# A change to a kernel

A Trainium2 kernel in Tile. Each change is traced through the code before it is run; then its result is given, and at the end why.

## The inputs

From the reference program:

~~~python
D_MODEL = 2048
BATCH = 1
SEQ = 256
DEPTH = 2
GRID_W = 64
HEAD_DIM = 128
N_MIX_HEADS = 12
N_KV_HEADS = 4
N_MEM_HEADS = 4
N_MEM = 256
NA_WIN_H = 8
NA_WIN_W = 16
Q_BLOCK = 128
D_FF = 4 * D_MODEL
ROPE_THETA = 10000.0
EPS = 1e-6
N_MIXERS = 2
N_A_LAYERS = (DEPTH + 1) // N_MIXERS
N_B_LAYERS = DEPTH // N_MIXERS
MIX_WIDTH = N_MIX_HEADS * HEAD_DIM
KV_WIDTH = N_KV_HEADS * HEAD_DIM
MEM_WIDTH = N_MEM_HEADS * HEAD_DIM
A_IN_WIDTH = 3 * MIX_WIDTH + MEM_WIDTH
B_IN_WIDTH = MIX_WIDTH + 2 * KV_WIDTH + MEM_WIDTH
CAT_WIDTH = MIX_WIDTH + MEM_WIDTH
kernel_name = "hybrid_natten_axialgqa_encoder"
_drawn_inputs = setup_inputs
def setup_inputs(seed: int = 0) -> dict:
    key = jax.random.key(seed)
    ks = jax.random.split(key, 16)
    f32 = jnp.float32
    def dense(k, shape, fan_in):
        return jax.random.normal(k, shape, f32) * (fan_in ** -0.5)
    def gain(k, shape):
        return 1.0 + 0.02 * jax.random.normal(k, shape, f32)
    return {
        "x": jax.random.normal(ks[0], (BATCH, SEQ, D_MODEL), f32),
        "mem": jax.random.normal(ks[1], (BATCH, N_MEM, D_MODEL), f32),
        "mem_norm": gain(ks[2], (D_MODEL,)),
        "attn_norm": gain(ks[3], (DEPTH, D_MODEL)),
        "mlp_norm": gain(ks[4], (DEPTH, D_MODEL)),
        "a_w_in": dense(ks[5], (N_A_LAYERS, D_MODEL, A_IN_WIDTH), D_MODEL),
        "a_rpb": 0.1 * jax.random.normal(ks[6], (N_A_LAYERS, N_MIX_HEADS, 2 * NA_WIN_H - 1, 2 * NA_WIN_W - 1), f32),
        "b_w_in": dense(ks[7], (N_B_LAYERS, D_MODEL, B_IN_WIDTH), D_MODEL),
        "b_q_norm": gain(ks[8], (N_B_LAYERS, HEAD_DIM)),
        "b_k_norm": gain(ks[9], (N_B_LAYERS, HEAD_DIM)),
        "w_mem_kv": dense(ks[10], (DEPTH, D_MODEL, 2 * MEM_WIDTH), D_MODEL),
        "w_o": dense(ks[11], (DEPTH, CAT_WIDTH, D_MODEL), CAT_WIDTH),
        "w_up": dense(ks[12], (DEPTH, D_MODEL, D_FF), D_MODEL),
        "w_down": dense(ks[13], (DEPTH, D_FF, D_MODEL), D_FF),
        "final_norm": gain(ks[14], (D_MODEL,)),
    }
def setup_inputs(seed=0):
    import zlib
    import numpy as np
    out = dict(_drawn_inputs(seed))
    spreads = {}
    factors = {'mem_norm': 8.0,
     'attn_norm': 7.34,
     'a_rpb': 3.061,
     'b_q_norm': 8.0,
     'b_k_norm': 8.0,
     'final_norm': 2.789}
    for name, (base, spread) in spreads.items():
        noise = np.random.default_rng([zlib.crc32(name.encode()), seed]).standard_normal(out[name].shape)
        drawn = base * np.exp(spread * noise) if base else spread * noise
        out[name] = __import__('jax').numpy.asarray(drawn.astype(out[name].dtype))
    for name, factor in factors.items():
        out[name] = (out[name] * factor).astype(out[name].dtype)
    return out
~~~

## The kernel

This version passes the check below. Parts that the changes do not touch are left out, as marked.

~~~python
import math
from contextlib import ExitStack, nullcontext
import numpy as np
import concourse.bass as bass
import concourse.tile as tile
from concourse import mybir
from concourse._compat import with_exitstack
F32 = mybir.dt.float32
F32R = mybir.dt.float32r
BF16 = mybir.dt.bfloat16
AF = mybir.ActivationFunctionType
ALU = mybir.AluOpType
AX = mybir.AxisListType
P = 128
D = 2048
SEQ = 256
NT = SEQ // P
KT = D // P
DFF = 8192
HD = 128
NH = 12
NKV = 4
NMH = 4
GRID_W = 64
WIN_H, WIN_W = 8, 16
ROWS = SEQ // GRID_W
THETA = 10000.0
EPS = 1e-6
SCALE = HD**-0.5
CH = 2048
HALF = CH // 2
# ... lines 32 to 40 stand in the diff
LAST_COPY_AT = 32
U_AT = 96
STILL_AT = 64
ENTRY_AT = 192
LONGER = {"hi": 128, "lo": 128}
COPY_AT = 384
MASKED = -1e30
C_COS = 0
C_SIN = C_COS + NT * HD
C_QN = C_SIN + NT * HD
C_KN = C_QN + HD
C_END = C_KN + HD
XW = KT * SEQ
GAINS = 5 * KT
G_MEM, G_A0, G_A1, G_M0, G_M1 = range(5)
NEAR = 160
STEP = SEQ - NEAR
class Work:
    def __init__(self, kind, src, acts, first, begins, last, start, done):
        self.kind, self.src, self.acts = kind, src, acts
        self.first, self.begins, self.last, self.start, self.done = first, begins, last, start, done
        self.early = self.behind = self.last_block = False
class Shifted:
    def __init__(self, room):
        self.room = room
    def __getitem__(self, key):
        _, k, s = key
        at = k * 512 + (s.start or 0)
        if k == KT - 1:
            at = k * 512 + (0 if s.start else SEQ + LAST_AT // 4)
        return self.room[:, at : at + SEQ]
class Plain:
    def __init__(self, shifted, last):
        self.shifted, self.last = shifted, last
    def __getitem__(self, key):
        _, k, s = key
        return self.shifted[key] if s.start or k < KT - 1 else self.last
class Near:
    def __init__(self, x):
        self.x = x
    def part(self, n):
        return self.x[:, n * SEQ : (n + 1) * SEQ]
    def out(self, ps):
        return ps
class Far:
    def __init__(self, x, head):
        self.x, self.head = x, head
    def part(self, n):
        return self.x[:, n, :, self.head, :]
    def out(self, ps):
        return ps.rearrange("p (c j) -> p c j", j=32)
class Entered:
    def __init__(self, room):
        self.rest = room[:, STILL_AT // 4 :][:, : HALF - P]
        self.first = room[:, (STILL_AT + ENTRY_AT) // 4 + HALF - P :][:, :P]
# ... lines 96 to 101 stand in the diff
        self.ahead = ahead[0], 8, *ahead[1:]
@with_exitstack
def encoder_kernel(ctx: ExitStack, tc: tile.TileContext, t: dict, out: bass.AP):
    nc = tc.nc
    pools = {}
    def opened(name, side="left", space=None, bufs=1):
        kw = {"space": space} if space else {}
        manager = tc.tile_pool(name=name, bufs=bufs, side=side, reuse_waits="tile", **kw)
        pools[name] = manager, manager.__enter__()
        return pools[name][1]
    def closed(*names):
# ... lines 113 to 115 left out
    keep = opened("keep")
    small = opened("small", bufs=3)
    dram = opened("dram", space=bass.MemoryType.DRAM)
    class at:
        pass
    def open_sums(layer=1, banks=4):
        at.banks = banks
# ... lines 123 to 125 left out
        at.ring = opened("ring")
        at.cat = opened("cat")
        for pool in (at.ring, at.cat):
            pool.tile([P, 64], F32, tag="pad", name="pad")
    def open_work():
        at.work = opened("work", side="right", bufs=2)
# ... lines 132 to 134 left out
    first = const.tile([P, GAINS + NT * D], F32, name="first")
    gains, mem0 = first[:, :GAINS], first[:, GAINS:]
    h = mem0.rearrange("p (a b) -> p a b", a=NT)
    raws = [at.ring.tile([P, CH], F32, tag="raw", bufs=3, name=f"raw{c}") for c in range(FIRST_CHUNKS)]
    def load_mem(j):
        s = slice(GAINS + j * 512 if j else 0, GAINS + (j + 1) * 512)
        nc.sync.dma_start(first[:, s], t["mem_rest"][j - 1] if j else t["mem_first"])
    for q in range(4):
        s = slice(q * 512, (q + 1) * 512)
# ... lines 144 to 149 left out
    for c, src in ((FIRST_CHUNKS, t["w_km0"][3]), (FIRST_CHUNKS + 1, t["w_vm0"][0])):
        soon[c] = at.work.tile([P, CH], F32, tag="l4", name="raw_l4")
        for part in (slice(0, HALF), slice(HALF, CH)) if c == FIRST_CHUNKS else (slice(0, CH),):
# ... lines 153 to 161 left out
    for _ in range(10):
        nc.tensor.matmul(idle, ones, ones, start=True, stop=True)
    def gain(which, k):
        return gains[:, which * KT + k : which * KT + k + 1]
    box: dict = {"layer": 0}
    plan: list = []
# ... lines 168 to 170 left out
    def halves_of(w):
        tiles = {}
        def load():
            tiles["raw"] = loaded(w.src, "U")
        def prep_early(hf):
            if w.early == "ring":
                tiles[hf] = new_half(w.kind)
                box["early", hf] = split(*tiles[hf], tiles["raw"][:, hf * HALF : (hf + 1) * HALF])
            else:
                tiles[hf] = half_of_side(tiles["raw"], hf, MOVING_AT)
        def prep(hf):
            if hf == 0:
                n = plan.index(w)
                if n in soon:
                    tiles["raw"] = soon.pop(n)
                else:
                    tiles["raw"] = at.ring.tile([P, CH], F32, tag="raw", bufs=3, name="raw")
                    box["load"] = nc.sync.dma_start(tiles["raw"], w.src)
            src = tiles["raw"][:, hf * HALF : (hf + 1) * HALF]
            if w.behind and hf == 1:
                tiles[hf] = new_half(w.kind)
                past(lambda: box.update(behind=split(*tiles[hf], src)),
                     box["cat" if w.last_block else "pT", NH - 2])
            elif plan[plan.index(w) - 1].last_block:
                tiles[hf] = new_half(w.kind)
                past(lambda: split(*tiles[hf], src), (box["added"], box["added"]) if hf else box["cat", NH - 1])
            elif w.behind and w.last_block and box["layer"]:
                tiles[hf] = new_half(w.kind)
                last = box["scaled", 2 * 4 + 1]
                past(lambda: split(*tiles[hf], src), (last, last))
            elif w.kind == "S" and hf == 0 and plan[plan.index(w) - 1].kind == "M":
                tiles[hf] = entered_half(src)
            else:
                tiles[hf] = new_half(w.kind)
                box["weights"] = split(*tiles[hf], src)
        def run(hf):
            if hf == 0:
                w.start(w)
            hi, lo = tiles.pop(hf)
            if w.kind == "S":
                s_products(w, hf * (KT // 2), KT // 2, hi, lo)
            else:
                if w.behind and w.last_block:
                    late_products(w, hf, hi, lo)
                    return
                if w.behind and hf == 1:
# ... lines 217 to 236 left out
        behind = plan[plan.index(w) - 1].last_block
# ... lines 238 to 255 left out
    def new_half(kind):
        s = slice(STILL_AT // 4, STILL_AT // 4 + HALF) if kind == "S" else slice(0, HALF)
        return tuple(at.ring.tile([P, HALF + n], F32R, tag=x, bufs=4, name=x)[:, s] for x, n in LONGER.items())
# ... lines 259 to 266 left out
    def later(n, fn, *args):
        pending.append((state["tick"] + n, fn, args))
# ... lines 269 to 276 left out
    def m_products(w, k0, nk, i, hi, lo, begins, ends, keep_order=False, part=(0, 512),
                   bank=None):
        acts = w.acts
        ps = w.ps[i if bank is None else bank][:, part[0] : part[1]]
        for j in range(nk):
# ... lines 282 to 284 left out
            first = nc.tensor.matmul(ps, ah, hi[:, s], start=st, stop=False)
# ... lines 286 to 292 left out
    def products(ps, acts, k0, nk, hi, lo, keep_order=False, first=None):
        for j in range(nk):
            k = k0 + j
            s = slice(j * P, (j + 1) * P)
            parts = [(hi, slice(0, SEQ)), (hi, slice(SEQ, 512)), (lo, slice(0, SEQ))]
            if k == KT - 1:
                parts[:2] = parts[1::-1]
            elif j == 0 and isinstance(lo, Entered):
                parts = parts[2:] + parts[:2]
# ... lines 302 to 307 left out
    def begin():
        box["memT"] = at.cat.tile([P, KT, 512], F32R, tag="cat", name="memT")
        tiles = {}
# ... lines 311 to 353 left out
    def add_s(src, acts, done, place=None):
# ... lines 355 to 363 left out
    def add_ms(blocks, acts, order, banks=None):
        ps = {}
        for n, (b, c) in enumerate(order):
            begins = all(o[0] != b for o in order[:n])
# ... lines 368 to 375 left out
    def split(dst_hi, dst_lo, src):
        first = nc.scalar.activation(dst_hi, src, AF.Copy)
        return first, nc.vector.tensor_tensor(dst_lo, src, dst_hi.bitcast(F32), op=ALU.subtract)
# ... lines 379 to 394 left out
    def split_pair(dst, src, which, k, by_quarters=False):
# ... lines 396 to 400 left out
        first = nc.scalar.activation(hi, src, AF.Copy, scale=g)
        return first, nc.vector.scalar_tensor_tensor(lo, src, g, hi.bitcast(F32), op0=ALU.mult, op1=ALU.subtract)
# ... lines 403 to 409 left out
    def summed(ps, name, row, factor=1.0):
        s = at.work.tile([P, SEQ], F32, tag="sum_s", name=f"{name}_s")
        nc.vector.scalar_tensor_tensor(s, ps, factor, row, op0=ALU.mult, op1=ALU.mult)
# ... lines 413 to 417 left out
        nc.vector.tensor_reduce(nm, src, axis=AX.X, op=ALU.max, negate=True)
# ... lines 419 to 426 left out
        return at.att.tile([P, NT, 512], F32, tag="two", bufs=1, name=name)
    def attend_near(qT, kT, bias):
# ... lines 429 to 437 left out
        room = at.work.tile([P, NT * SEQ], F32, tag="sc", bufs=3, name="sc")
# ... lines 439 to 481 left out
    def turned_near(room):
        blocks = at.work.tile([P, NT * SEQ], F32, tag="sc", bufs=3, name="sc_t")
        own = room[:, : NT * (NEAR + 32)].rearrange("p (k x) -> p k x", k=NT)[:, :, :P]
# ... lines 485 to 514 left out
    def attend3(pT, v, head, cat):
# ... lines 516 to 518 left out
        ps = av[:, :SEQ].rearrange("p (a c) -> p a c", a=4) if by_quarters else av[:, :SEQ]
        for k in range(NT):
            if near:
                ps = av.rearrange("p (n q) -> p n q", n=2)[:, :, k * STEP :][:, :, :NEAR]
                p2 = pT[:, :, 64 - 32 * k :][:, :, : 2 * NEAR].rearrange("p n (g x) -> p n g x", x=64)[:, :, :, :32]
# ... lines 524 to 532 left out
        hi, lo, src = cat[:, head, :SEQ], cat[:, head, SEQ:], av[:, :SEQ]
# ... lines 534 to 542 left out
    def attention(jobs, at, gap=1, steps=(0, 1, 3, 4), rest=0):
# ... lines 544 to 569 left out
    def wide(name, at=0):
        room = keep.tile([P, KT * 512 + P], F32R, tag="wide", name=name)
        return room[:, at // 4 : at // 4 + KT * 512].rearrange("p (a b) -> p a b", b=512)
    def shifted(name):
        return Shifted(keep.tile([P, KT * 512 + P], F32R, tag="wide", name=name))
    def keys(name):
        return at.work.tile([P, NMH, 512], F32R, tag="keys", bufs=1, name=name)
    def values(tag, name, bufs=None):
        return at.work.tile([P, 2, NT, 512], F32R, tag=tag, bufs=bufs, name=name)
# ... lines 579 to 679 left out
    def a_q_done(hd):
        def f(w):
            q = at.work.tile([P, 512], F32R, tag="b_y", name="qT")
            s = summed(w.ps, "q", box["x_row"], SCALE)
            split(q[:, :SEQ], q[:, SEQ:], s)
            box["q", hd] = q
        return f
    def a_k_done(hd):
        def f(w):
            k = at.work.tile([P, 512], F32R, tag="b_y2", name="kT")
            s = summed(w.ps, "k", box["x_row"])
            split(k[:, :SEQ], k[:, SEQ:], s)
# ... lines 692 to 695 left out
    def a_qm_done(hd):
        def f(w):
            if hd == 0:
                box["cat"] = at.cat.tile([P, KT, 512], F32R, tag="cat", name="cat0")
            q = at.work.tile([P, 512], F32R, tag="b_y", name="qmT")
            s = summed(w.ps, "qm", box["x_row"], SCALE)
            split(q[:, :SEQ], q[:, SEQ:], s)
# ... lines 703 to 711 left out
    def sum_squares(which, i, nb):
        sq = at.side.tile([P, 512], BF16, tag="junk", bufs=1, name="sq")
        nc.scalar.activation(sq, h[:, i, nb * 512 : (nb + 1) * 512], AF.Square,
                             accum_out=ssq[which][:, i, nb : nb + 1])
    def mean_square(which, n, name):
        s = small.tile([P, NT], F32, tag="ss0", name="ss_t")
        nc.vector.tensor_reduce(s, ssq[which][:, :, :n], axis=AX.X, op=ALU.add)
        v = keep.tile([P, NT], F32, tag=name, name=name)
        nc.vector.tensor_scalar(v, s, 1.0 / (n * 512), EPS, op0=ALU.mult, op1=ALU.add)
# ... lines 721 to 725 left out
    def o_done(layer, nb):
        which = 2 * layer
        def guard():
            box["near"] = mean_square(which, GUARD, "near")
            box["scale"] = keep.tile([P, NT], F32, tag="scale", name="scale")
            nc.gpsimd.tensor_tensor(box["scale"], box["near"], mhalf[:, :NT], op=ALU.pow)
            box["hT"] = shifted(f"hT{layer}")
        def begun():
            y = at.side.tile([P, NT, 512], F32, tag="T", bufs=2, name="h_s")
            for i in range(NT):
                nc.scalar.activation(y[:, i, :], h[:, i, D - 512 :], AF.Copy, scale=box["scale"][:, i : i + 1])
            box["begun"] = y
        def scaled(b):
            if b < 2:
                box["room", b] = at.side.tile([P, 2, 1024], F32, tag="b", bufs=3, name="h_t")
                y = box["room", b][:, 0]
            else:
                y = at.side.tile([P, 1024], F32, tag="T", bufs=2, name="h_s")
            for i in range(NT):
                nc.scalar.activation(y[:, i * 512 : (i + 1) * 512], h[:, i, b * 512 : (b + 1) * 512], AF.Copy,
                                     scale=box["scale"][:, i : i + 1])
            box["raw", b] = far_blocks(lambda i: y[:, i * 512 : (i + 1) * 512], (box["room", b % 2][:, 1], y))
        def landed(b):
            arrived(box["hT"], box["raw", b], b * 4, (G_M0, G_M1)[layer])
        def inv():
            v = mean_square(which, 4, "full")
            box["inv"] = keep.tile([P, NT], F32, tag="inv", name="inv")
            nc.vector.reciprocal(v, v)
            nc.vector.tensor_tensor(box["inv"], v, box["near"], op=ALU.mult)
            box["ninv"] = keep.tile([P, NT], F32, tag="ninv", name="ninv")
            nc.vector.tensor_scalar(box["ninv"], box["inv"], -1.0, None, op0=ALU.mult)
        def f(w):
            if nb == 0:
                closed("work")
                at.side = opened("side", side="right")
            def add():
                for i in range(NT):
                    hs = h[:, i, nb * 512 : (nb + 1) * 512]
                    added = nc.vector.tensor_tensor(hs, w.ps[i], hs, op=ALU.add)
                if nb == 0:
                    box["added"] = added
            def squares():
                for i in range(NT):
                    sum_squares(which, i, nb)
            if nb < 3:
                add()
                squares()
            if nb == GUARD - 1:
                later(1, guard)
                for n, fn, *args in ((2, scaled, 0), (3, scaled, 1), (4, scaled, 2), (4, landed, 0), (5, landed, 1),
                                     (7, landed, 2), (7, begun)):
                    later(n, lambda fn=fn, args=args: past(lambda: fn(*args), box["weights"]))
            if nb == 3:
                y = box["begun"]
                for i in range(NT):
                    box["summed"] = nc.vector.scalar_tensor_tensor(y[:, i, :], w.ps[i], box["scale"][:, i : i + 1],
                                                                   y[:, i, :], op0=ALU.mult, op1=ALU.add)
                box["ready"] = transposed(box["hT"], lambda i, k: y[:, i, k % 4 * P : (k % 4 + 1) * P],
                                          list(range(12, KT)), (G_M0, G_M1)[layer])
                later(8, past, add)
                later(10, past, squares)
                later(12, past, inv)
        return f
    def add_o(layer):
        first, second, third, late = 3, 0, 1, 2
        for n in (0, 2):
            if n:
                order = [(b, c) for b in range(2) for c in range(4)]
            else:
                order = [(b, c) for b in range(2) for c in (first, second)]
                order += [(b, c) for c in (third, late) for b in range(2)]
            add_ms([([t[f"w_o{layer}"][nb * 4 + c] for c in range(4)], o_done(layer, nb)) for nb in (n, n + 1)],
                   parts_of("cat"), order)
            if layer and n == 0:
# ... lines 800 to 808 stand in the diff
        raw = at.side.tile([P, CH], F32, tag=tag, bufs=3 if tag == "b" else 2, name=f"raw_{tag}")
        nc.sync.dma_start(raw, src)
        return raw
    def up_grains(layer, m):
        own = {}
        lead = m < LEAD
        def load():
            own["raw"] = loaded(t[f"w_up{layer}"][m], "U")
        def prep(hf):
            with tc.issue_after(box["summed"].ins) if m in (1, 2) else nullcontext():
                prepared(hf)
        def prepared(hf):
            half = 2 * m + hf
            if lead and (half in (2, 4) or half > 4 and half % 3 == 2):
                if half < 5:
                    room = at.side.tile([P, 2, HALF], F32R, tag="b", bufs=3, name="u_b")
                    own[hf] = room[:, 0], room[:, 1]
                else:
                    s = slice(U_AT // 4, U_AT // 4 + HALF)
                    own[hf] = tuple(at.mlp.tile([P, CH], F32R, tag=x, name=f"u_{x}")[:, s] for x in ("th", "tl"))
                box["splits"].append(split(*own[hf], own["raw"][:, hf * HALF : (hf + 1) * HALF]))
            else:
                own[hf] = half_of_side(own["raw"], hf)
            if not lead and hf == 0:
                room = at.side.tile([P, 256], F32R, tag="junk", bufs=1, name="u_0")
                own["first"] = room[:, COPY_AT // 4 :][:, :P]
                nc.scalar.activation(own["first"], own["raw"][:, :P], AF.Copy)
        def run(hf):
            if m == hf == 0:
                closed("cat", "ring")
                at.mlp = opened("mlp")
                box["z"] = [at.mlp.tile([P, 4, 512], F32, tag=f"z{q}", name=f"z{q}") for q in range(2)]
                box["z_set"] = set()
                last = at.mlp.tile([P, 14 * P], F32R, tag="a", bufs=6, name="hT_l")[:, LAST_COPY_AT // 4 :][:, :SEQ]
                nc.scalar.activation(last, box["hT"][:, KT - 1, :SEQ].bitcast(F32), AF.Copy)
                box["hT0"] = Plain(box["hT"], last)
            if hf == 0:
                if lead:
                    own["ps"] = at.acc.tile([P, 512], F32, tag="acc", name="ps_u")[:, :SEQ]
                else:
                    own["ps"] = sum_of("up")[:, :SEQ]
            with tc.issue_after(box["late"].ins) if m == hf == 0 else nullcontext():
                products(own["ps"], box["hT0" if lead else "hT"], hf * (KT // 2), KT // 2, *own.pop(hf),
                         keep_order=not lead, first=own.pop("first", None))
        def after():
            squared(layer, m, own["ps"])
        soon = (8, 8, 3) if m == 1 else SOONER
        return [Grain(lambda: run(0), None, load, None, lambda: prep(0), soon),
                Grain(lambda: run(1), after, None, None, lambda: prep(1), SOONER)]
    def squared(layer, m, ps):
        e = m % 2
        if e == 0:
            box["c"] = at.mlp.tile([P, 8, P], F32, tag="c", bufs=2, name="c")
# ... lines 862 to 868 left out
        if pair >= max(STEPPED):
            a = at.mlp.tile([P, 2, 4, P], F32R, tag="a", bufs=6, name="a_p")
            split(a[:, 0], a[:, 1], c[:, :4])
        else:
            nc.vector.tensor_tensor(c[:, 4, :], c[:, 0, :], c[:, 2, :], op=ALU.subtract)
            nc.vector.tensor_tensor(c[:, 5:7, :], c[:, 0:8:4, :], c[:, None, 1, :].to_broadcast([P, 2, P]), op=ALU.add)
            box["made"] = nc.vector.tensor_tensor(c[:, 7, :], c[:, 3, :], c[:, 6, :], op=ALU.subtract)
            a = at.mlp.tile([P, 2, 7, P], F32R, tag="a", bufs=6, name="a_s")
            split(a[:, 0], a[:, 1], c[:, 1:])
            if pair >= min(STEPPED):
                n = pair - min(STEPPED)
                if n == 0:
                    box["a_0"] = at.mlp.tile([P, max(STEPPED) - min(STEPPED), 2, P], F32R, tag="a", bufs=6, name="a_0")
                split(box["a_0"][:, n, 0], box["a_0"][:, n, 1], c[:, 0])
        box["a", pair] = a
        if m == UPS - 1 and layer == 1:
            later(2, load_gf)
    def left_of(k, i):
        pair, block = min(STEPPED) + k // 2, k % 2 * 2 + i
        a = box["a", pair]
        if pair < max(STEPPED):
            if block == 0:
                return tuple(box["a_0"][:, pair - min(STEPPED), b, :] for b in range(2))
            block -= 1
        return tuple(a[:, b, block, :] for b in range(2))
# ... lines 894 to 899 stand in the diff
                              t[f"w_pair{layer}"][j * 2 + q])
        def behind(fn, far=4):
            return (lambda: past(fn, box["splits"][-far])) if n < 2 else fn
# ... lines 903 to 921 stand in the diff
            if n == 0 and which == "first":
                open_strassen(layer)
            hi, lo = own.pop(which)
            a = box["a", j]
            for name, ai, bi in products:
                if begins:
                    sum_of(name)
                ps, s = box["ps"][name], slice(bi * 512, (bi + 1) * 512)
                ins = nc.tensor.matmul(ps, a[:, 0, ai, :], hi[:, s], start=begins, stop=False)
                pin(ins)
                nc.tensor.matmul(ps, a[:, 0, ai, :], lo[:, s], start=False, stop=False)
                nc.tensor.matmul(ps, a[:, 1, ai, :], hi[:, s], start=False, stop=ends)
        def after(products):
            if ends:
                for name, _, _ in products:
                    taken(q, name)
        def after_second():
            after(SECOND)
            if ends:
# ... lines 941 to 954 stand in the diff
            box["unused"].add(x)
    def sum_of(name):
        if name in box["unused"]:
            box["unused"].remove(name)
        else:
            box["ps"][name] = at.sums.tile([P, 512], F32, tag=name, name="ps_u" if name == "up" else name)
        return box["ps"][name]
    def columns_of(i, q, b):
        return h[:, i, q * 1024 + b * 512 : q * 1024 + (b + 1) * 512]
    def add_scaled(hs, src, factor):
        nc.vector.scalar_tensor_tensor(hs, src, factor, hs, op0=ALU.mult, op1=ALU.add)
    def taken(q, name):
        ps, inv = box["ps"][name], box["inv"]
        if name in DIRECT:
            i, b = DIRECT[name]
            add_scaled(columns_of(i, q, b), ps, inv[:, i : i + 1])
            return
        z = box["z"][q][:, SHARED.index(name), :]
        if q in box["z_set"]:
            nc.vector.tensor_tensor(z, ps, z, op=ALU.add)
        else:
            nc.scalar.activation(z, ps, AF.Copy)
    DIRECT = {"p2": (1, 0), "p3": (1, 1), "p4": (0, 0)}
    SHARED = ("p1", "p5", "p6", "p7")
    def folded(q, gap):
        z1, z5, z6, z7 = (box["z"][q][:, n, :] for n in range(4))
        inv, ninv = box["inv"], box["ninv"]
        def add(d, x, y, op=ALU.add):
            return lambda: nc.vector.tensor_tensor(d, x, y, op=op)
# ... lines 984 to 990 stand in the diff
    def plain_grains(layer, nb, at_chunk):
        last = layer == 1 and nb == REST[-1]
        w = Work("M", None, left_of, 0, True, True, None, finish if last else down_done(layer, nb))
# ... lines 994 to 1009 stand in the diff
            if last:
                w.ps.append(at.acc.tile([P, 512], F32, tag="acc", name="ps_m"))
        def run(n):
            if last:
                return
            c, hf, k0, nk = PIECES[n]
            if n == 0:
                begin()
            for i in range(NT):
                m_products(w, k0, nk, i, *own[c, hf], n == 0, n == len(PIECES) - 1)
        def after():
# ... lines 1021 to 1024 left out
            for i, bank, part in ((0, 0, (0, 512)), (1, 1, (0, 256)), (1, 2, (256, 512))):
                for n, (c, hf, k0, nk) in enumerate(PIECES):
                    m_products(w, k0, nk, i, *own[c, hf], n == 0, n == len(PIECES) - 1, keep_order=True, part=part,
                               bank=bank)
                w.done(w, i, bank, *part)
        return [Grain(lambda n=n: run(n), after if n == len(PIECES) - 1 else None,
                      (lambda c=c: load(c)) if hf == 0 else None, None, lambda c=c, hf=hf: prep(c, hf), SOON)
                for n, (c, hf, _, _) in enumerate(PIECES)]
    SOON, SOONER = (8, 5, 4), (8, 8, 4)
    STEPS = steps_of_runs()
    def add_mlp(layer):
        for m in range(LEAD):
            plan.extend(up_grains(layer, m))
# ... lines 1038 to 1047 stand in the diff
        box["gf"] = keep.tile([P, D], F32, tag="wide", name="gf")
        nc.sync.dma_start(box["gf"], bass.AP(tensor=t["gf"].tensor, offset=t["gf"].offset, ap=[[0, P], [1, D]]))
    def times_gf(nb):
        s = slice(nb * 512, (nb + 1) * 512)
        for i in range(NT):
# ... lines 1053 to 1060 stand in the diff
                later(1, times_gf, nb)
                return
            n = REST.index(nb)
            if n == 0:
                box["nT"] = wide("nT1", 480)
            def turn():
                if n == 1:
                    both = at.mlp.tile([P, 2, 1024], F32, tag=f"z{1 - RUNS[-1][0]}", name="n_z")
                    room = both[:, 0], both[:, 1]
                else:
                    room = [at.side.tile([P, 1024], F32, tag="T", bufs=2, name="n_t") for _ in range(2)]
                box["raw", nb] = far_blocks(lambda i: h[:, i, nb * 512 : (nb + 1) * 512], room)
            def come():
                arrived(box["nT"], box["raw", nb], nb * 4, G_A1)
            if n < 2:
                later(1, turn)
                later(3, come)
            elif n == 2:
                later(2, lambda: past(turn, box["rest"]))
                later(7, lambda: past(come, box["early", 1]))
            else:
                later(2, lambda: past(turn, box["early", 0]))
                later(5, lambda: past(come, box["weights"]))
                closed("mlp")
                open_ring()
                def norm():
                    box["rstd"] = keep.tile([P, NT], F32, name="rstd1")
                    v = mean_square(1, 4, "full")
                    nc.gpsimd.tensor_tensor(box["rstd"], v, mhalf[:, :NT], op=ALU.pow)
                later(2, norm)
        return f
    def finish(w, i, bank, begin, end):
        def mean(src, before):
            m = small.tile([P, 1], F32, tag="rs_v", name="fin_v")
            nc.vector.scalar_tensor_tensor(m, src, 1.0 / D, before, op0=ALU.mult, op1=ALU.add)
            return m
        x, y = D - 512 + begin, D - 512 + end
        hs = h[:, i, x:y]
        nc.vector.scalar_tensor_tensor(hs, w.ps[bank][:, begin:end], box["inv"][:, i : i + 1], hs,
                                       op0=ALU.mult, op1=ALU.add)
        if begin:
            m = small.tile([P, 1], F32, tag="rs_v", name="fin_v")
            sq = at.side.tile([P, 3, 512], F32, tag="T", bufs=2, name="sq_t")[:, 0, : end - begin]
            nc.vector.tensor_tensor_reduce(sq, hs, hs, 1.0 / D, box["mean"], ALU.mult, ALU.add, m)
        else:
            q = small.tile([P, 1], F32, tag="ss0", name="ss_f")
            sq = at.side.tile([P, 512], BF16, tag="junk", bufs=1, name="sq")
            nc.scalar.activation(sq[:, begin:end], hs, AF.Square, accum_out=q)
        if begin == 0:
            s = small.tile([P, 1], F32, tag="rs_r", name="ss_t")
            nc.vector.tensor_reduce(s, ssq[3][:, i, :3], axis=AX.X, op=ALU.add)
            v = small.tile([P, 1], F32, tag="rs_v", name="fin_v")
            nc.vector.tensor_scalar(v, s, 1.0 / D, EPS, op0=ALU.mult, op1=ALU.add)
            box["mean"] = v
            m = box["mean"] = mean(q, box["mean"])
        if end < 512:
            nc.vector.tensor_tensor(hs, hs, box["gf"][:, x:y], op=ALU.mult)
# ... lines 1118 to 1120 left out
        nc.vector.scalar_tensor_tensor(hs, hs, r, box["gf"][:, x:y], op0=ALU.mult, op1=ALU.mult)
        nc.scalar.activation(h[:, i, :512], h[:, i, :512], AF.Copy, scale=r)
        nc.vector.tensor_scalar(h[:, i, 512:x], h[:, i, 512:x], r, None, op0=ALU.mult)
        for eng, a, b in ((nc.sync, x, D), (nc.scalar, 0, 512), (nc.sync, 512, x)):
# ... lines 1125 to 1143 left out
    def rope_load():
        box["cst"] = at.work.tile([P, C_END], F32, tag="l4", name="cst")
        pin(nc.sync.dma_start(box["cst"], t["cst"]))
        later(4, rope_tables, "k", C_KN)
    def heads_T(src, nh, dst):
        for a in range(0, nh, 2):
# ... lines 1150 to 1154 left out
            split(dst[:, a : a + 2, :SEQ], dst[:, a : a + 2, SEQ:], pt)
    def room_of_head(name):
        return at.work.tile([P, 1024], F32, tag="pT", bufs=3, name=name)
    def keys_far(src, dst):
        far_blocks(lambda i: src[i], (room_of_head("h_b"), dst[:, 1].bitcast(F32).rearrange("p c k j -> p (c k j)")))
    def keys_split(dst):
        hi, lo = (dst[:, n].rearrange("p c k j -> p (c k j)") for n in range(2))
        split(hi, lo, lo.bitcast(F32))
    def queries_far(src):
        box["q_raw"] = far_blocks(lambda i: src[i], (room_of_head("h_b"), room_of_head("h_r")))
    def queries_split(dst):
        hi, lo = (dst[:, :, n * SEQ : (n + 1) * SEQ].rearrange("p k (c j) -> p k c j", j=32) for n in range(2))
        split(hi, lo, box["q_raw"].rearrange("p t a k j -> p k (t a) j"))
# ... lines 1168 to 1183 left out
    def normed_heads(w, wait=False):
        cg, sg = box["rope"]
        outs = []
        def turned_by(y, y2, o, i):
# ... lines 1188 to 1191 left out
            for a in range(2):
                for b in range(2):
                    nc.vector.tensor_tensor(y2v[:, :, a, b, :], yv[:, :, a, 1 - b, :],
                                            sv[:, None, a, b, :].to_broadcast([P, 4, 32]), op=ALU.mult)
            nc.vector.tensor_tensor(o, o, y2, op=ALU.add)
        for i in range(NT):
# ... lines 1198 to 1205 left out
            for j in range(4):
                nc.scalar.activation(y[:, j, :], w.ps[i][:, j * HD : (j + 1) * HD], AF.Copy, scale=r[:, j : j + 1])
# ... lines 1208 to 1215 left out
    def b_k_done(w):
        outs = normed_heads(w)
        box["kT"] = at.work.tile([P, 2, NT * 4, NKV, 32], F32R, tag="keys", bufs=1, name="kT1")
        later(4, keys_far, outs, box["kT"])
        later(6, keys_split, box["kT"])
        later(3, rope_tables, "q", C_QN, SCALE)
# ... lines 1222 to 1224 left out
    def b_q_done(blk):
        def f(w):
            outs = normed_heads(w, blk == 2)
            qT = at.work.tile([P, 4, 512], F32R, tag="l4", name="qT1")
            if blk == 0:
                later(1, queries_far, outs)
                later(3, queries_split, qT)
            elif blk in (2,):
                later(1, queries_aside, outs)
                later(1, queries_beside, qT)
            else:
                later(1, heads_T, outs, 4, qT)
# ... lines 1237 to 1245 left out
    def b_qm_done(w):
# ... lines 1247 to 1249 left out
        for i in range(NT):
            y = at.work.tile([P, 4, HD], F32, tag="b_y", name="b_ym").rearrange("p a b -> p (a b)")
            nc.scalar.activation(y, w.ps[i], AF.Copy, scale=rs[:, i : i + 1])
            outs.append(y)
        qT = at.work.tile([P, 4, 512], F32R, tag="l4", name="qmT1")
        box["cat"] = at.cat.tile([P, KT, 512], F32R, tag="cat", name="cat1")
        later(1, queries_far, outs)
        later(3, queries_split, qT)
        attention([(qT[:, j, :], box["km"][:, j, :], None, head_of(box["vm"], j), NH + j, box["cat"])
                   for j in range(NMH)], 3, 2)
    def blocks(nb):
        return [t["w_b"][nb * 4 + c] for c in range(4)]
    def to_work():
        closed("side")
# ... lines 1264 to 1266 left out
        later(1, rope_load)
    add_ms([(blocks(5), b_qm_done), (blocks(3), b_k_done)], parts_of("nT"),
           [(b, REST[c]) for b, c in ((0, 0), (0, 1), (0, 2), (1, 0), (0, 3), (1, 1), (1, 2), (1, 3))])
    for w in plan[-8:-5]:
        w.early = True
    plan[-7].early, plan[-6].early = "ring", "last"
# ... lines 1273 to 1277 left out
    for j in range(8):
        later(min(3 + j, 9), mem_squares, j)
    later(2, lambda: pin(nc.sync.dma_start(ident, t["ident"])))
    later(10, mem_stats)
    later(21, x_load)
    for j in range(8):
        later(24 + j, x_norm, j)
    later(25, x_stats)
# ... lines 1286 to 1288 left out
def steps_of_runs():
    done, steps = [0, 0], []
    for q, n in RUNS:
        for _ in range(n):
# ... lines 1293 to 1295 left out
def chunks_left(nb):
    return range((STEPPED[nb // 2] - min(STEPPED)) // 2, (DFF // P // 2 - min(STEPPED)) // 2)
def s_chunks(w):
    n = w.shape[1] // P
    return np.ascontiguousarray(w.reshape(KT, P, n, P).transpose(2, 1, 0, 3)).reshape(n, P, CH)
def m_chunks(w):
    k, n = w.shape
    x = w.reshape(k // D, 4, 4, P, n // 512, 512).transpose(0, 4, 1, 3, 2, 5)
    return np.ascontiguousarray(x).reshape(-1, P, CH)
def pair_chunks(w):
    x = w.reshape(-1, 2, P, 2, 2, 512).transpose(0, 3, 2, 1, 4, 5)
    x = x.reshape(-1, 2, P, 4, 512)[:, :, :, [3, 0, 2, 1]]
# ... lines 1308 to 1314 stand in the diff
def by_blocks(x):
    return np.ascontiguousarray(x.reshape(P, -1, 512).transpose(1, 0, 2))
def columns(v):
    return np.ascontiguousarray(v.reshape(KT, P).T)
def expanded_bias(rpb):
    nh = rpb.shape[0]
    cols = np.arange(GRID_W)
    c0 = np.clip(cols - WIN_W // 2, 0, GRID_W - WIN_W)
    tok = by_column()
    row, col = tok // GRID_W, tok % GRID_W
    res = np.empty((nh, P, NT, NEAR), np.float32)
# ... lines 1326 to 1334 left out
def rope_angles():
    tok = by_column()
    half = HD // 2
    inv = np.power(np.float32(THETA), -np.arange(0, half, 2, dtype=np.float32) / np.float32(half)).astype(np.float32)
    row = (tok // GRID_W).astype(np.float32)[:, None] * inv
    col = (tok % GRID_W).astype(np.float32)[:, None] * inv
# ... lines 1341 to 1343 left out
def kernel(**inputs):
# ... lines 1345 to 1358 left out
    arrays = {
# ... lines 1360 to 1366 left out
        "gf": np.ascontiguousarray(a["final_norm"]),
# ... lines 1368 to 1374 left out
    for i in range(2):
# ... lines 1376 to 1380 left out
        arrays[f"w_plain{i}"] = plain_chunks(a["w_down"][i][min(STEPPED) * 2 * P :])
# ... lines 1382 to 1387 left out
    out = nc.dram_tensor("out_0", (SEQ, D), F32, kind="ExternalOutput").ap()
# ... lines 1389 to 1391 left out
    return r.results[0]["out_0"].reshape(1, SEQ, D)
~~~

## The check

Each version is built for the chip and then run in the instruction-level simulator with its race detector on. The run must end, and the outputs must be finite and agree with the reference within bounds. A version can fail by a data race, a semaphore race, a deadlock, NaN or inf, wrong values, a read of memory that it has not written, or a refusal by the build. The simulator fills memory that was never written with NaN and refuses most reads of bytes that still belong to an earlier tile. Tile gives a tile its slot at its first write; tiles of one tag take their slots in the order in which the code first writes them, while other ready work may be reordered; a deadlock over slots is found when the kernel is built.

## Change 1, to the kernel above

~~~diff
--- before.py
+++ after.py
@@ -32,9 +32,11 @@
 FIRST_CHUNKS = 3
 UPS = DFF // P
 LEAD = 6
-RUNS = ((1, 4), (0, 8), (1, 8), (0, 8), (1, 8), (0, 8), (1, 8), (0, 6))
+RUNS = ((1, 4), (0, 8), (1, 8), (0, 8), (1, 8), (0, 8), (1, 8), (0, 8))
 STEPPED = [sum(n for x, n in RUNS if x == q) for q in range(2)]
-REST = (2, 0, 1, 3)
+REST = (0, 1, 2, 3)
+LEFT = REST[2:]
+LIFT_TWO = 54
 GUARD = 3
 MOVING_AT = 160
 LAST_AT = 224
@@ -96,6 +98,12 @@
     def __getitem__(self, key):
         s = key[1]
         return self.rest[:, s.start - P : s.stop - P] if s.start else self.first
+class Joined:
+    def __init__(self, first, second):
+        self.first, self.second = first, second
+    def __getitem__(self, key):
+        s = key[1]
+        return self.second[:, s.start - HALF : s.stop - HALF] if s.start >= HALF else self.first[:, s]
 class Grain:
     def __init__(self, run, after=None, load=None, pre=None, prep=None, ahead=(8, 5, 3), lift=None):
         self.run, self.after, self.stages = run, after, (load, lift, pre, prep)
@@ -800,9 +808,11 @@
                 plan[-1].behind = plan[-2].behind = plan[-1].last_block = True
     FIRST = ("p3", 6, 0), ("p1", 0, 1), ("p2", 2, 2)
     SECOND = ("p7", 4, 0), ("p6", 5, 1), ("p4", 1, 2), ("p5", 3, 3)
+    def side_pair(place):
+        s = slice(place // 4, place // 4 + HALF)
+        return tuple(at.side.tile([P, HALF + 64], F32R, tag=n, bufs=2, name=n)[:, s] for n in ("uh", "ul"))
     def half_of_side(raw, hf, place=0):
-        s = slice(place // 4, place // 4 + HALF)
-        tiles = tuple(at.side.tile([P, HALF + 64], F32R, tag=n, bufs=2, name=n)[:, s] for n in ("uh", "ul"))
+        tiles = side_pair(place)
         box.setdefault("splits", []).append(split(*tiles, raw[:, hf * HALF : (hf + 1) * HALF]))
         return tiles
     def loaded(src, tag):
@@ -894,6 +904,7 @@
     def down_grains(layer, n, begins, ends, sooner):
         q, j = STEPS[n]
         own = {}
+        alone = n - (UPS - LEAD)
         def load():
             own["b"] = at.side.tile([P, 4, 512], F32, tag="b", bufs=3, name="b")
             nc.sync.dma_start(own["b"].rearrange("p a b -> p (a b)"),
@@ -903,19 +914,34 @@
         def lift():
             b, s = own["b"], at.side.tile([P, 4, 512], F32, tag="T", bufs=2, name="t")
             own["t"] = s
+            if n >= LIFT_TWO:
+                nc.scalar.activation(s[:, 0:4:3, :], b[:, 3:, :].to_broadcast([P, 2, 512]), AF.Copy)
+                nc.gpsimd.dma_start(s[:, 0:4:3, :], b[:, :2, :], accum_op=ALU.add)
+                return
             nc.scalar.activation(s[:, 3, :], b[:, 3, :], AF.Copy)
             nc.gpsimd.dma_start(s[:, 3, :], b[:, 1, :], accum_op=ALU.add)
         def pre():
             b, s = own["b"], own["t"]
             with tc.issue_after(box["made"].ins) if n == 2 else nullcontext():
-                nc.vector.tensor_tensor(s[:, 0, :], b[:, 3, :], b[:, 0, :], op=ALU.add)
+                if n < LIFT_TWO:
+                    nc.vector.tensor_tensor(s[:, 0, :], b[:, 3, :], b[:, 0, :], op=ALU.add)
             nc.vector.tensor_tensor(s[:, 1, :], s[:, 0, :], b[:, 1, :], op=ALU.add)
             nc.vector.tensor_tensor(s[:, 2, :], s[:, 1, :], b[:, 2, :], op=ALU.add)
         def prep_first():
+            src = own["b"].rearrange("p a b -> p (a b)")[:, : 3 * 512]
+            if alone == 1:
+                parts = [side_pair(0) for _ in range(2)]
+                for tiles, s in zip(parts, (slice(0, HALF), slice(HALF, 3 * 512))):
+                    split(*(x[:, : s.stop - s.start] for x in tiles), src[:, s])
+                own["first"] = tuple(Joined(*x) for x in zip(*parts))
+                return
             own["first"] = tuple(at.mlp.tile([P, 3 * 512], F32R, tag=x, name=x) for x in ("bh", "bl"))
-            split(*own["first"], own["b"].rearrange("p a b -> p (a b)")[:, : 3 * 512])
+            split(*own["first"], src)
         def prep_second():
-            own["second"] = tuple(at.mlp.tile([P, CH], F32R, tag=x, name=x) for x in ("th", "tl"))
+            if alone == 0:
+                own["second"] = tuple(at.side.tile([P, CH], F32R, tag="U", bufs=2, name=x) for x in ("eh", "el"))
+            else:
+                own["second"] = tuple(at.mlp.tile([P, CH], F32R, tag=x, name=x) for x in ("th", "tl"))
             with tc.issue_after(box["relu"].ins) if n == 0 else nullcontext():
                 split(*own["second"], own["t"].rearrange("p a b -> p (a b)"))
         def run(which, products):
@@ -941,14 +967,17 @@
                 box["z_set"].add(q)
             if ends and j == STEPPED[q] - 1:
                 folded(q, 0.5 if n == len(STEPS) - 1 else 3)
+                if n == len(STEPS) - 1:
+                    for nb in (0, 1):
+                        later(3 + 2 * nb, down_done(layer, nb), None)
         return [Grain(lambda: run("first", FIRST), lambda: after(FIRST), load, behind(pre), behind(prep_first, 4 if n else 1),
                       (12, 8, 4) if sooner else (12, 5, 4), behind(lift)),
                 Grain(lambda: run("second", SECOND), after_second, None, None, behind(prep_second), SOONER)]
     def open_strassen(layer):
         closed(*[x for x in reversed(list(pools)) if x in ("ps_acc", "ps_att")])
         at.sums = opened("ps_sums", space=bass.MemoryType.PSUM)
-        first = ["p3", "p5", "p1", "p2"]
-        second = ["up"] + [x[0] for x in SECOND[:3]]
+        first = ["p3", "up", "p1", "p2"]
+        second = ["p5"] + [x[0] for x in SECOND[:3]]
         box["ps"], box["unused"] = {}, set()
         for x in first + second if layer else second + first:
             box["ps"][x] = at.sums.tile([P, 512], F32, tag=x, name="ps_u" if x == "up" else x)
@@ -984,7 +1013,7 @@
         def out(i, b, z, factor):
             return lambda: add_scaled(columns_of(i, q, b), z, factor[:, i : i + 1])
         for n, fn in enumerate((out(1, 0, z1, inv), add(z6, z6, z1, ALU.subtract), add(z7, z6, z7, ALU.subtract),
-                                add(z6, z6, z5, ALU.subtract), out(1, 1, z6, inv), out(0, 0, z7, inv),
+                                out(0, 0, z7, inv), add(z6, z6, z5, ALU.subtract), out(1, 1, z6, inv),
                                 add(z7, z7, z5, ALU.subtract),
                                 out(0, 1, z7, ninv))):
             later(1 + int(gap * n), lambda fn=fn: past(fn, box["splits"][-2]))
@@ -994,16 +1023,17 @@
         nc_ = len(chunks_left(nb))
         own = {}
         def load(c):
-            own[c] = loaded(t[f"w_plain{layer}"][at_chunk + c], "Ub"[(at_chunk + c) % 2])
+            own[c] = loaded(t[f"w_plain{layer}"][at_chunk + c], "b")
         def prep(c, hf):
-            if (at_chunk + c) % 2 == 0:
+            room = "buut"[(at_chunk + c) % 2 * 2 + hf]
+            if room == "u":
                 own[c, hf] = half_of_side(own[c], hf, MOVING_AT)
             else:
-                own[c, hf] = tuple(at.mlp.tile([P, HALF], F32R, tag="bt"[hf] + x, name=f"{x}_p") for x in "hl")
+                own[c, hf] = tuple(at.mlp.tile([P, HALF], F32R, tag=room + x, name=f"{x}_p") for x in "hl")
                 box["rest"] = split(*own[c, hf], own[c][:, hf * HALF : (hf + 1) * HALF])
         PIECES = [(c, hf, (2 - nc_ + c) * 4 + hf * 2, 2) for c in range(nc_) for hf in range(2)]
         def begin():
-            if nb == REST[0]:
+            if nb == LEFT[0]:
                 closed("ps_sums")
                 open_sums(layer)
             w.ps = [at.acc.tile([P, 512], F32, tag="acc", name="ps_m") for _ in range(NT)]
@@ -1038,10 +1068,11 @@
         for n, (q, _) in enumerate(STEPS):
             begins = n == 0 or STEPS[n - 1][0] != q
             ends = n == len(STEPS) - 1 or STEPS[n + 1][0] != q
-            up, down = up_grains(layer, LEAD + n), down_grains(layer, n, begins, ends, n >= len(STEPS) - 5)
-            plan.extend((down[0], up[0], up[1], down[1]))
+            up = up_grains(layer, LEAD + n) if LEAD + n < UPS else []
+            down = down_grains(layer, n, begins, ends, n >= len(STEPS) - 5)
+            plan.extend((down[0], *up, down[1]))
         c = 0
-        for nb in REST:
+        for nb in LEFT:
             plan.extend(plain_grains(layer, nb, c))
             c += len(chunks_left(nb))
     def load_gf():
@@ -1053,8 +1084,9 @@
             nc.vector.tensor_tensor(h[:, i, s], h[:, i, s], box["gf"][:, s], op=ALU.mult)
     def down_done(layer, nb):
         def f(w):
-            for i in range(NT):
-                add_scaled(h[:, i, nb * 512 : (nb + 1) * 512], w.ps[i], box["inv"][:, i : i + 1])
+            if w:
+                for i in range(NT):
+                    add_scaled(h[:, i, nb * 512 : (nb + 1) * 512], w.ps[i], box["inv"][:, i : i + 1])
             for i in range(NT):
                 sum_squares(2 * layer + 1, i, nb)
             if layer == 1:
@@ -1308,7 +1340,7 @@
     return np.ascontiguousarray(x).reshape(-1, P, CH)
 def plain_chunks(w):
     x = w.reshape(-1, 4, P, 4, 512).transpose(3, 0, 2, 1, 4)
-    x = [x[nb, c] for nb in REST for c in chunks_left(nb)]
+    x = [x[nb, c] for nb in LEFT for c in chunks_left(nb)]
     return np.ascontiguousarray(np.stack(x)).reshape(-1, P, CH)
 def by_feature(x):
     return np.ascontiguousarray(x.T.reshape(KT, P, SEQ).transpose(1, 0, 2)).reshape(P, XW)
~~~

### Trace

1. The hunks in order.
   - Constants: last run 6→8, `REST` reordered, `LEFT=(2,3)`, `LIFT_TWO=54`.
   - `Joined`: a view over two SBUF tiles.
   - `side_pair`: factored out of `half_of_side` (tags `uh`, `ul`).
   - `alone`: step number beyond the last up.
   - `lift`/`pre`: from n=54, blocks 0 and 3 of tag `T` come from one activation and one accumulating DMA.
   - `prep_first`/`prep_second`: the two extra steps use `uh`/`ul` and `U`.
   - Last step: queues `down_done` for nb 0 and 1.
   - `open_strassen`: PSUM tags `up` and `p5` swap places.
   - `folded`: one output moved earlier.
   - `plain_grains`: loads use `b`; splits use `b,u,u,t`.
   - `add_mlp`, `down_done`, `plain_chunks`: follow `LEFT`, accept no `w`.

2. Counts. q0 has 8+8+8+8=32 and q1 4+8+8+8=28, so `STEPPED=[32,28]` and there are 60 steps. `UPS-LEAD`=58, so n=58 and 59 have no up grains and `alone` is 0 and 1. DFF//P//2=32 pairs, so q0 is covered by Strassen steps. `chunks_left` is range(2,2) for nb 0,1 and range(0,2) for nb 2,3. `LEFT` stacks four chunks, indexed 0..3. Host and kernel agree.

3. Are all seven products available for pairs 30 and 31? `pair >= max(STEPPED)` is now never true, so 28..31 take `a_s` with c1..c7. `a_0` becomes [P,4,2,P], 4 KiB in a slot sized for 7 KiB. `left_of` uses `a_0` for block 0 and block-1 otherwise. The values fit.

4. Tag `a`, six slots. Pair p is made at n=2p-5: 28 at n=51, 29 at 53, 30 at 55, 31 at 57. At n=51 live tiles are 24..28 and `a_0`, six. Pair 24 is last read at n=52, 25 at 53, 26 at 54, each before the next tile is made. This closes.

5. Ticks: let t0 be the grain D59b. Then D59a=-1, D58b=-2, D58a=-3, D57b=-4, U63b=-5, U63a=-6, D57a=-7. Plain grains of nb 2 are t1..t4, of nb 3 t5..t8. For these steps `sooner` gives load 12, lift 8, pre 8, prep 4 ahead, counting the grain itself.

6. `lift`: `s[:, 0:4:3, :]` names blocks 0 and 3. Both get b3, then the DMA adds b0 and b1: b3+b0 and b3+b1, the old values. `b[:, 3:, :]` is [P,1,512] broadcast to two, a read; the destinations are distinct. The Trainium skill's DMA page requires accumulation from GpSimd, and `nc.gpsimd.dma_start` is used. It also warns about other accesses to accumulated bytes while the DMA is in flight; Tile orders the activation before it and `pre`'s reads after it. Two elements result if the slice rounds up as Python's does.

7. `T`, two slots. Lift 59 comes at -8, while t57 is last read by `prep_second` at D57b-3=-7, and t58 holds the other slot. Is that a cycle on ScalarE? The split of t57 needs only t57 and `th`/`tl`, not t59. Other ready work may be reordered past the write that waits for a slot, and no printed `issue_after` edge binds that split for n=57. Only a stall results.

8. `b`, three slots. b59 loads after b56 has been split at -15. Plain chunk 0 loads at -6 into b57's slot (split at -10), chunk 1 at -4 into b58's (split -6), chunk 2 at -2 into b59's (split -4). Chunk 3 at t0 takes chunk 0's, whose second half is split at -1. `prep` reads `own[c]` under the same key that `load` sets.

9. `U` for `eh`, `el`: prepared at -5. Raw 63 was split at -9 and -8, so both 8 KiB slots free up. The next user is an early load of the later layer, after D58b.

10. `uh`/`ul`, two slots. D59a takes both at -4, after U63a and U63b. U63b's matmuls are at -5, with operands split at -8, so the wait is on work that needs nothing from D59a. Piece 1 (t2) prepares at -1 and waits for D59a at -1; D59a's operands are already split. `Joined` maps starts 0 and 512 to the first part and 1024 to second[:, 0:512], the 512 columns written. 160/4+1024=1064 fits 1088.

11. `bh`/`bl`: D58a at -3, piece 0 prepared at -2, then piece 4 at t2. `th`/`tl`: D57b is followed by D59b (prepared at -3), then piece 3 at t1. Each waits only for an earlier grain. `box["rest"]` is set by pieces 0, 3, 4 and 7, before `turn` reads it at t6.

12. `open_strassen` still makes eight distinct tags, one bank each. Accumulators of q0 start at n=52 with `begins` and end at n=59, where `after` reads them. `ps_sums` closes at t1. No bank has two groups at once.

13. `folded` at gap 0.5: delays are 1,1,2,2,3,3,4,4. out(1,0) is at t1, out(0,0) at t2, out(1,1) at t3, out(0,1) at t4. The moved output reads z7, which the z6 subtraction of z5 does not alter, and precedes z7's own change. `p2`, `p3`, `p4` are added at t0. Columns of nb 0 are complete by t2, those of nb 1 by t4; `down_done` runs at t3 and t5.

14. Layer 1: `times_gf` for nb 0, 2, 1 runs at t4, t5, t6, and `finish` at t8. `load_gf` was issued at -3, after the last read of `hT` at -5. All three squares exist before `ssq[3][:, i, :3]` is reduced.

15. Layer 0, `T` again: nb 0 turns at t4 and comes at t6; nb 2 turns at t6. Both fall at t6, but the first was queued at t3 and the second at t4, so insertion order places the read first. The far side, nb 3 against nb 2, has the old spacing of nb 3 against nb 1, four grains, and `box["early", 1]` keeps its own.

16. Layer 0, the `z1` room: `folded(1, 3)` is queued at D51b=-28 and ends at -6, so `n_z` at t6 finds it free. But nb 1 comes at 5+3=t8, and nb 3's `closed("mlp")` also stands at t8. Does the read follow the close? Formerly nb 0 came at t9 against a close at t12; the margin is gone. If due work is drained ahead of a grain's run, `come` is traced first. The loop that drains `pending` is left out, so this stays open.

17. `nT1` is made at t3, after all up products, and `REST` in the next layer's order indexes the same weight chunk and k range. Consumers stay consistent.

18. Weighing: arithmetic, slots and banks close. The riskiest new access is `come` for nb 1 against `closed("mlp")` at one tick; next is the uneven slice `0:4:3`. The printed lines show no certain fault. `later(3 + 2 * nb, down_done(layer, nb), None)` sits right behind the folded outputs it needs. The forecast is a pass.

Verdict before the run: it passes the check (chance of passing: 69 in 100).

### Result

The version passed the check. It also gave the right result on a Trainium2 chip.

## Why change 1 passed

A near version deadlocked:

~~~text
DeadlockException: Deadlock detected!
Tile nT1_11310 (needed by I-11383, InstActivation from kernel.py::403) is waiting for a slot of tag 'wide' of pool 'keep' (bufs=1); all of that tag's slots are held by end_11185.
Tile n_t_11392 (needed by I-11395, InstDMACopy from kernel.py::478) is waiting for a slot of tag 'T' of pool 'side' (bufs=2); all of that tag's slots are held by n_t_11330, n_t_11391.
Tile uh_11511 (needed by I-11513, InstActivation from kernel.py::379) is waiting for a slot of tag 'uh' (without tag= or offset=, a tile's tag is its name) of pool 'side' (bufs=2); all of that tag's slots are held by uh_11408, uh_11424.
[cut]
~~~

From that version to this one (the hunks that bear on the fault; one other is left out):

~~~diff
--- before.py
+++ after.py
@@ -99,4 +99,10 @@
         s = key[1]
         return self.rest[:, s.start - P : s.stop - P] if s.start else self.first
+class Joined:
+    def __init__(self, first, second):
+        self.first, self.second = first, second
+    def __getitem__(self, key):
+        s = key[1]
+        return self.second[:, s.start - HALF : s.stop - HALF] if s.start >= HALF else self.first[:, s]
 class Grain:
     def __init__(self, run, after=None, load=None, pre=None, prep=None, ahead=(8, 5, 3), lift=None):
@@ -803,7 +809,9 @@
     FIRST = ("p3", 6, 0), ("p1", 0, 1), ("p2", 2, 2)
     SECOND = ("p7", 4, 0), ("p6", 5, 1), ("p4", 1, 2), ("p5", 3, 3)
+    def side_pair(place):
+        s = slice(place // 4, place // 4 + HALF)
+        return tuple(at.side.tile([P, HALF + 64], F32R, tag=n, bufs=2, name=n)[:, s] for n in ("uh", "ul"))
     def half_of_side(raw, hf, place=0):
-        s = slice(place // 4, place // 4 + HALF)
-        tiles = tuple(at.side.tile([P, HALF + 64], F32R, tag=n, bufs=2, name=n)[:, s] for n in ("uh", "ul"))
+        tiles = side_pair(place)
         box.setdefault("splits", []).append(split(*tiles, raw[:, hf * HALF : (hf + 1) * HALF]))
         return tiles
@@ -921,10 +929,13 @@
             nc.vector.tensor_tensor(s[:, 2, :], s[:, 1, :], b[:, 2, :], op=ALU.add)
         def prep_first():
+            src = own["b"].rearrange("p a b -> p (a b)")[:, : 3 * 512]
             if alone == 1:
-                box["end"] = keep.tile([P, KT * 512 + P], F32R, tag="wide", name="end")
-                own["first"] = tuple(box["end"][:, x * 1536 : (x + 1) * 1536] for x in range(2))
-            else:
-                own["first"] = tuple(at.mlp.tile([P, 3 * 512], F32R, tag=x, name=x) for x in ("bh", "bl"))
-            split(*own["first"], own["b"].rearrange("p a b -> p (a b)")[:, : 3 * 512])
+                parts = [side_pair(0) for _ in range(2)]
+                for tiles, s in zip(parts, (slice(0, HALF), slice(HALF, 3 * 512))):
+                    split(*(x[:, : s.stop - s.start] for x in tiles), src[:, s])
+                own["first"] = tuple(Joined(*x) for x in zip(*parts))
+                return
+            own["first"] = tuple(at.mlp.tile([P, 3 * 512], F32R, tag=x, name=x) for x in ("bh", "bl"))
+            split(*own["first"], src)
         def prep_second():
             if alone == 0:
@@ -961,5 +972,5 @@
                         later(3 + 2 * nb, down_done(layer, nb), None)
         return [Grain(lambda: run("first", FIRST), lambda: after(FIRST), load, behind(pre), behind(prep_first, 4 if n else 1),
-                      (12, 8, 3 if alone == 1 else 4) if sooner else (12, 5, 4), behind(lift)),
+                      (12, 8, 4) if sooner else (12, 5, 4), behind(lift)),
                 Grain(lambda: run("second", SECOND), after_second, None, None, behind(prep_second), SOONER)]
     def open_strassen(layer):
@@ -1065,5 +1077,5 @@
             c += len(chunks_left(nb))
     def load_gf():
-        box["gf"] = box["end"][:, 3072 : 3072 + D].bitcast(F32)
+        box["gf"] = keep.tile([P, D], F32, tag="wide", name="gf")
         nc.sync.dma_start(box["gf"], bass.AP(tensor=t["gf"].tensor, offset=t["gf"].offset, ap=[[0, P], [1, D]]))
     def times_gf(nb):
~~~

The easiest break was the operand room of the last step, `alone == 1`. This version takes it from `side_pair(0)` twice, joined by `Joined`: 1024 columns in one pair and 512 in the other. `uh`/`ul` have two slots each, and their earlier users are U63a and U63b, whose operands were split at ticks -9 and -8. Tag `wide`, with one slot, passes from `hT0` to `nT1` with nothing in between, and `gf` takes its own `wide` tile in layer 1.

The near version put `end` between them. The message names the pair: `nT1_11310` waits for `wide`, held by `end_11185`. The waits on `T` and `uh` likely follow, since the rooms and early halves behind them cannot be freed until `nT1` is written and read.

The printed part of the message does not show which access kept `end` unreleased. The printed lines give it only `split`, the FIRST matmuls and, through `box["end"]`, `load_gf` with its users. The exact link stays unproved.

The rule comes from the builder and its message: a slot passes on only when every access to its holder is done. The deadlocked build gave no program.

The trace in hindsight. Step 10 decided it: it traces the two pairs of D59a through `uh`/`ul` and finds no wait on its own work. Step 17 only touches `wide`, with `nT1` made at t3, and never asks what could hold that slot.

Step 13 is false in "`p2`, `p3`, `p4` are added at t0": `p3` and `p2` are in `FIRST`, taken after D59a at t-1; only `p4` is at t0. Its conclusion stands.

Step 16 left the t8 order of `come` against `closed("mlp")` open on the unprinted `pending` loop. Step 7 rested on ready work being reordered, and step 6 on the slice `0:4:3`. The build and the simulator and chip passes show that none of these was a fault in this version.

To carry over. When a late step borrows a one-slot tag between two long-lived tiles, list every access to the borrowed tile, including views kept in a shared name, and check that all can finish before the next holder's first write.
